# A change to a kernel

A Trainium2 kernel in Tile for eight cores. Each change is traced through the code before it is run; then its result is given, and at the end why.

## The inputs

From the reference program:

~~~python
D_MODEL = 1024
BATCH = 1
SEQ = 1024
DEPTH = 1
MLSTM_HEADS = 4
MLSTM_HEAD_DIM = D_MODEL // MLSTM_HEADS
MLSTM_WIDTH = MLSTM_HEADS * MLSTM_HEAD_DIM
MLSTM_CONV = 4
MLSTM_CHUNK = 128
ATTN_GROUPS = ((128, 1), (512, 4), (2048, 16))
ATTN_HEADS_PER_GROUP = 8
ATTN_HEAD_DIM = 64
ATTN_N_GROUPS = len(ATTN_GROUPS)
ATTN_HEADS = ATTN_N_GROUPS * ATTN_HEADS_PER_GROUP
ATTN_WIDTH = ATTN_HEADS * ATTN_HEAD_DIM
ATTN_OUT = ATTN_HEADS_PER_GROUP * ATTN_HEAD_DIM
ATTN_BLOCK = 128
N_BUCKETS = 32
MAX_DISTANCE = 2048
D_FF = -(-8 * D_MODEL // (3 * 256)) * 256
EPS = 1e-6
IN_SIZES = (MLSTM_WIDTH, MLSTM_WIDTH, MLSTM_WIDTH, 2 * MLSTM_HEADS, MLSTM_WIDTH,
            ATTN_WIDTH, ATTN_WIDTH, ATTN_WIDTH, 2 * D_MODEL)
IN_WIDTH = sum(IN_SIZES)
kernel_name = "hybrid_mlstm_dilated_swa_gated"
_drawn_inputs = setup_float32
def setup_float32(seed: int = 0) -> dict:
    key = jax.random.key(0)
    ks = jax.random.split(key, 20)
    nrm = lambda k, shape, scale: jax.random.normal(k, shape, jnp.float32) * scale
    x = jax.random.normal(ks[0], (BATCH, SEQ, D_MODEL), jnp.float32)
    norm_mix_g = 1.0 + nrm(ks[1], (DEPTH, D_MODEL), 0.02)
    w_in = nrm(ks[2], (DEPTH, D_MODEL, IN_WIDTH), D_MODEL ** -0.5)
    ig_bias = nrm(ks[3], (DEPTH, MLSTM_HEADS), 0.1)
    fg_bias = jnp.linspace(3.0, 6.0, MLSTM_HEADS, dtype=jnp.float32)[None] + nrm(ks[4], (DEPTH, MLSTM_HEADS), 0.1)
    b_gate_if = jnp.concatenate([ig_bias, fg_bias], axis=-1)
    conv_w = nrm(ks[5], (DEPTH, MLSTM_CONV, 2 * MLSTM_WIDTH), MLSTM_CONV ** -0.5)
    conv_b = nrm(ks[6], (DEPTH, 2 * MLSTM_WIDTH), 0.02)
    mlstm_norm_g = 1.0 + nrm(ks[7], (DEPTH, MLSTM_WIDTH), 0.02)
    w_proj_a = nrm(ks[8], (DEPTH, MLSTM_WIDTH, D_MODEL), MLSTM_WIDTH ** -0.5)
    w_proj_b = nrm(ks[9], (DEPTH, ATTN_OUT, D_MODEL), ATTN_OUT ** -0.5)
    w_out = nrm(ks[10], (DEPTH, D_MODEL, D_MODEL), D_MODEL ** -0.5)
    norm_ffn_g = 1.0 + nrm(ks[11], (DEPTH, D_MODEL), 0.02)
    w_gate = nrm(ks[12], (DEPTH, D_MODEL, D_FF), D_MODEL ** -0.5)
    w_up = nrm(ks[13], (DEPTH, D_MODEL, D_FF), D_MODEL ** -0.5)
    w_down = nrm(ks[14], (DEPTH, D_FF, D_MODEL), D_FF ** -0.5)
    rel_bias = nrm(ks[15], (N_BUCKETS, ATTN_HEADS), 0.5)
    norm_final_g = 1.0 + nrm(ks[16], (D_MODEL,), 0.02)
    return {"x": x, "norm_mix_g": norm_mix_g, "w_in": w_in, "b_gate_if": b_gate_if,
            "conv_w": conv_w, "conv_b": conv_b, "mlstm_norm_g": mlstm_norm_g,
            "w_proj_a": w_proj_a, "w_proj_b": w_proj_b, "w_out": w_out,
            "norm_ffn_g": norm_ffn_g, "w_gate": w_gate, "w_up": w_up, "w_down": w_down,
            "rel_bias": rel_bias, "norm_final_g": norm_final_g}
def setup_float32(seed=0):
    import zlib
    import numpy as np
    out = dict(_drawn_inputs(seed))
    spreads = {}
    factors = {'norm_mix_g': 4.859,
     'conv_b': 64.0,
     'mlstm_norm_g': 22.676,
     'norm_ffn_g': 10.653,
     'norm_final_g': 23.332}
    for name, (base, spread) in spreads.items():
        noise = np.random.default_rng([zlib.crc32(name.encode()), seed]).standard_normal(out[name].shape)
        drawn = base * np.exp(spread * noise) if base else spread * noise
        out[name] = __import__('jax').numpy.asarray(drawn.astype(out[name].dtype))
    for name, factor in factors.items():
        out[name] = (out[name] * factor).astype(out[name].dtype)
    return out
def setup_inputs():
    return {k: jnp.asarray(v).astype(jnp.bfloat16) for k, v in setup_float32(0).items()}
~~~

## The kernel

This version passes the check below. Parts that the changes do not touch are left out, as marked.

~~~python
import contextlib
import math
import ml_dtypes
import numpy as np
import concourse.bass as bass
import concourse.tile as tile
from concourse import mybir
from concourse.replica_groups import get_hbm_peer
BF = mybir.dt.bfloat16
F32 = mybir.dt.float32
ALU = mybir.AluOpType
ACTF = mybir.ActivationFunctionType
AX = mybir.AxisListType
S = 1024
D = 1024
# ... lines 16 to 23 left out
C_VA = 7176
# ... lines 25 to 27 left out
GROUPS = [list(range(8))]
# ... lines 29 to 52 left out
def _kernel(tc, ins, outs):
    nc = tc.nc
    x = ins["x"][0]
    w_in = ins["w_in"][0]
# ... lines 57 to 67 left out
    scr_v = nc.dram_tensor("scr_v", [1024, 128], BF)
    pid_s = nc.sync.partition_id()
# ... lines 70 to 72 left out
    def kx(ap):
        return ap.rearrange("(k p) c -> p k c", p=128)
    issued = []
    def wdma(out, in_):
        i = nc.sync.dma_start(out=out, in_=in_)
        if len(issued) >= 3:
            tc.add_manual_dep(
                i.ins, issued[-3].ins.name,
                mybir.DependencyInfo(mybir.DependencyClass.Sync, mybir.DependencyReason.DATA), reason="bounded queue",
            )
        issued.append(i)
    def wload(dst, src, kt):
        for k0 in range(0, kt, 2):
            wdma(dst[:, k0 : k0 + 2, :], kx(src[k0 * 128 : (k0 + 2) * 128, :]))
    with contextlib.ExitStack() as es:
        cpool = es.enter_context(tc.sbuf_pool(name="consts", bufs=1))
        wpool = es.enter_context(tc.sbuf_pool(name="wring", bufs=4))
        ps = es.enter_context(tc.psum_pool(name="ps", bufs=1))
        def psg(shape, dt=F32, name="g"):
            return ps.tile(shape, dt, tag="g", bufs=5, name=name)
        idb = cpool.tile([128, 128], BF, name="idb")
        idf = cpool.tile([128, 128], F32, name="idf")
        ones128 = cpool.tile([128, 128], F32, name="ones128")
        onb = cpool.tile([128, 128], BF, name="onb")
# ... lines 97 to 103 stand in the diff
        p1 = es.enter_context(contextlib.ExitStack())
        a1 = p1.enter_context(tc.sbuf_pool(name="a1", bufs=1))
        pH = es.enter_context(contextlib.ExitStack())
        aH = pH.enter_context(tc.sbuf_pool(name="aH", bufs=1, side="right"))
        p0 = es.enter_context(contextlib.ExitStack())
        a0 = p0.enter_context(tc.sbuf_pool(name="a0", bufs=1, side="right"))
# ... lines 110 to 114 left out
        wA = wpool.tile([128, KT, 768], BF, tag="w", name="wA")
        wB = wpool.tile([128, KT, 834], BF, tag="w", name="wB")
        wk, watt, wq = wA[:, :, 0:128], wA[:, :, 128:512], wA[:, :, 512:768]
        wv, wva, wo, wg = wB[:, :, 0:130], wB[:, :, 130:322], wB[:, :, 322:578], wB[:, :, 578:834]
        wif = aH.tile([128, KT, 8], BF, name="wif")
        own_s = pid_s * 128
        oth_s = (pid_s // 2) * 256 + 128 - (pid_s % 2) * 128
        nc.vector.memset(onb[:], 1.0)
        nc.vector.memset(ones128[:], 1.0)
        nc.scalar.dma_start(out=idb[:], in_=c_idb[:])
        nc.scalar.dma_start(out=gr[0:8, :], in_=ins["norm_mix_g"][0].rearrange("(k p) -> k p", p=128))
        nc.scalar.dma_start(out=gr[8:16, :], in_=ins["norm_ffn_g"][0].rearrange("(k p) -> k p", p=128))
        for t in range(8):
            nc.sync.dma_start(out=xts[t][:], in_=x[t * 128 : (t + 1) * 128, :])
            if t == 0:
                nc.scalar.dma_start(out=idf[:], in_=c_f32[:, 0:128])
        att_cols = ((C_KA, 0), (C_KA, 1), (C_QA, 0), (C_QA, 1), (C_QA, 2), (C_KA, 2))
        for j in (0, 1, 4, 5, 2, 3):
            base, g = att_cols[j]
            wdma(watt[:, :, 64 * j : 64 * j + 64], kx(w_in[:, bass.ds(pid_s * 64 + (base + 512 * g), 64)]))
        wdma(wk, kx(w_in[:, bass.ds(own_s + 1024, 128)]))
        nc.sync.dma_start(out=wif[:], in_=kx(w_in[:, C_IF : C_IF + 8]))
        for i, o in enumerate((own_s + 1024, own_s, oth_s)):
            nc.sync.dma_start(out=cpr[0:4, 128 * i : 128 * i + 128], in_=ins["conv_w"][0][:, bass.ds(o, 128)])
            nc.sync.dma_start(out=cpr[4:5, 128 * i : 128 * i + 128], in_=ins["conv_b"][:, bass.ds(o, 128)])
        wdma(wv[:, :, 0:128], kx(w_in[:, bass.ds(own_s + C_V, 128)]))
        nc.gpsimd.dma_start(out=tabr[:], in_=ins["rel_bias"][:, :].rearrange("b (g h) -> b g h", g=3))
        nc.gpsimd.dma_start(out=sel[:], in_=c_sel[:])
        hT = aH.tile([128, KT, S + 4], BF, name="hT")
        rb = aH.tile([128, S + 4], F32, name="rb")
        kraw = a1.tile([128, S + 4], BF, tag="kx", name="kraw")
        k_own = a1.tile([128, S], BF, name="k_own")
# ... lines 147 to 153 stand in the diff
        nc.gpsimd.memset(rb[:, 0:4], 0.0)
        nc.gpsimd.memset(kraw[:, 0:4], 0.0)
        bias2 = aH.tile([128, 64, 2], BF, name="bias2")
        nc.gpsimd.memset(bias2[:], NEG)
# ... lines 158 to 167 stand in the diff
        pgr = psg([128, 16], BF, name="pgr")
        nc.tensor.transpose(pgr[:], gr[:], idb[0:16, 0:16])
        nc.vector.tensor_copy(cols[:], pgr[:])
        ss = a1.tile([128, 8], F32, name="ss")
        rT = a1.tile([128, 8], F32, name="rT")
        def hts(k, a, n):
            return hT[:, k, 4 + a : 4 + a + n]
        def xsquare(t):
            junk = a0.tile([128, D], BF, tag="junk", bufs=1, name="junk")
            nc.scalar.activation(junk[:], xts[t][:], ACTF.Square, accum_out=ss[:, t : t + 1])
        def xquarter(qd):
            for h in range(2):
                pt = psg([128, 4, 256], BF, name="pt")
                for u in range(2):
                    for kk in range(4):
                        k = 4 * h + kk
                        nc.tensor.transpose(
                            pt[:, kk, u * 128 : (u + 1) * 128], xts[2 * qd + u][:, k * 128 : (k + 1) * 128], idb[:]
# ... lines 186 to 204 left out
        def kproj(n):
            pp = psg([128, 512], name="pk")
# ... lines 207 to 211 left out
        qA = aH.tile([128, S], BF, name="qA")
# ... lines 213 to 215 left out
        def attproj(j, n):
            sl = slice(n * 512, (n + 1) * 512)
            pp = psg([128, 512], name="patt")
# ... lines 219 to 224 left out
        def attevac(j, n, pp):
            sl = slice(n * 512, (n + 1) * 512)
# ... lines 227 to 273 left out
        bias01 = aH.tile([128, 2, 256], BF, name="bias01")
        b2tmp = aH.tile([128, 64], BF, name="b2tmp")
        for g in range(2):
            nc.sync.dma_start(
                out=bias01[:, g, :], in_=bass.AP(scr_f, 128 + 384 * g, [[1151, 128], [1, 256]])
            )
        for a in range(2):
            nc.sync.dma_start(
                out=b2tmp[64 * a : 64 * a + 64, :], in_=bass.AP(scr_f, 128 + 768, [[1151, 64], [1, 64]])
            )
        bif = a1.tile([128, 8], BF, name="bif")
        nc.sync.dma_start(out=bif[:], in_=ins["b_gate_if"][:, :].to_broadcast([128, 8]))
        tri = a1.tile([128, 128], F32, name="tri")
        nc.sync.dma_start(out=tri[:], in_=c_f32[:, 128:256])
        tmask = a1.tile([128, 2, 128], F32, name="tmask")
        nc.sync.dma_start(out=tmask[:].rearrange("p a b -> p (a b)"), in_=c_tm[:, bass.ds((pid_s % 2) * 256, 256)])
        gmb = a1.tile([128, 256], BF, name="gmb")
        for i, o in enumerate((oth_s, own_s)):
            nc.sync.dma_start(
                out=gmb[:, 128 * i : 128 * i + 128], in_=ins["mlstm_norm_g"][:, bass.ds(o, 128)].to_broadcast([128, 128])
# ... lines 294 to 300 stand in the diff
        wa = wpool.tile([128, 8, 1024], BF, tag="w", name="wa")
        wload(wa, ins["w_proj_a"][0], 8)
        wout = wpool.tile([128, 8, 1024], BF, tag="w", name="wout")
        wload(wout, ins["w_out"][0], 8)
        hq = aH.tile([128, KT, 4, 132], BF, name="hq")
        rbq = aH.tile([128, 4, 132], F32, name="rbq")
        for j in range(4):
            o = (pid_g % 2) * 128 + 256 * j
            nc.gpsimd.tensor_copy(hq[:, :, j, :], hT[:, :, bass.ds(o, 132)])
            nc.gpsimd.tensor_copy(rbq[:, j, :], rb[:, bass.ds(o, 132)])
        nc.gpsimd.memset(msgA[:], 0.0)
        pcv = psg([128, 3, 8], BF, name="pcv")
        ccv = a1.tile([128, 3, 8], F32, name="ccv")
        for c in range(3):
            nc.tensor.transpose(pcv[:, c, 0:5], cpr[:, c * 128 : (c + 1) * 128], idb[0:5, 0:5])
        nc.vector.tensor_copy(ccv[:, :, 0:5], pcv[:, :, 0:5])
        nc.vector.tensor_copy(wv[:, :, 128:129], wif[:, :, bass.ds(pid_v // 2, 1)])
        nc.vector.tensor_copy(wv[:, :, 129:130], wif[:, :, bass.ds(pid_v // 2 + 4, 1)])
# ... lines 319 to 322 left out
        a3 = pa3.enter_context(tc.sbuf_pool(name="a3", bufs=1, side="right", reuse_waits="tile"))
        Sx = []
        for l, c0 in enumerate((0, 128, 0, 512, 0)):
            sx = a3.tile([128, S - c0], F32, name=f"sx{l}")
            Sx.append((sx, c0))
        mx = a3.tile([128, S], F32, tag="f4", name="mx")
        mxb = a3.tile([128, S], BF, tag="h2", name="mxb")
        am = a3.tile([128, 8], BF, name="am")
# ... lines 331 to 337 stand in the diff
            sl = slice(n * 512, (n + 1) * 512)
            p = psg([128, 512], name="pS0")
            if l == 0:
                for t in range(4):
                    ks = slice((n * 4 + t) * 128, (n * 4 + t + 1) * 128)
                    nc.tensor.matmul(
                        p[:, t * 128 : (t + 1) * 128], lhsT=k01[0:64, ks], rhs=qA[0:64, ks], start=True, stop=True
                    )
                nc.vector.tensor_tensor(
                    Sx[0][0][:, sl].rearrange("p (t i) -> p t i", t=4), p[:].rearrange("p (t i) -> p t i", t=4),
                    bias01[:, 0, 0:128].unsqueeze(1).to_broadcast([128, 4, 128]), ALU.add,
                )
            elif l == 1:
                ts = [t for t in range(4) if n * 4 + t > 0]
                for t in ts:
                    T = n * 4 + t
                    nc.tensor.matmul(
                        p[:, t * 128 : (t + 1) * 128], lhsT=k01[0:64, (T - 1) * 128 : T * 128],
                        rhs=qA[0:64, T * 128 : (T + 1) * 128], start=True, stop=True,
                    )
                f = ts[0] * 128
                nc.vector.tensor_tensor(
                    Sx[1][0][:, n * 512 + f - 128 : n * 512 + 384].rearrange("p (t i) -> p t i", i=128),
                    p[:, f:512].rearrange("p (t i) -> p t i", i=128),
                    bias01[:, 0, 128:256].unsqueeze(1).to_broadcast([128, len(ts), 128]), ALU.add,
                )
            elif l in (2, 3):
                dn_ = l - 2
                ks = slice((n - dn_) * 512, (n - dn_ + 1) * 512)
                for r in range(4):
# ... lines 368 to 382 stand in the diff
                        p[:].rearrange("p (i b a) -> p b i a", b=8, a=2)[:, b, :, :],
                        lhsT=k2[:, b * 128 : (b + 1) * 128],
                        rhs=qC[:, sl].rearrange("p (i b a) -> p b i a", b=8, a=2)[:, b, :, :],
                        start=(b == 0), stop=False, skip_group_check=True,
                    )
                addbias(
                    p[:].rearrange("p (i b a) -> p i b a", b=8, a=2),
                    bias2[:, n * 32 : (n + 1) * 32, :].unsqueeze(2).to_broadcast([128, 32, 8, 2]),
                )
                nc.scalar.copy(Sx[4][0][:, sl], p[:])
        def premax(n):
            a0_, b0_ = n * 512, (n + 1) * 512
            sl = slice(a0_, b0_)
            nc.vector.tensor_tensor(mx[:, sl], Sx[0][0][:, sl], Sx[2][0][:, sl], ALU.max)
            lo = max(a0_, 128)
            nc.vector.tensor_tensor(mx[:, lo:b0_], mx[:, lo:b0_], Sx[1][0][:, lo - 128 : b0_ - 128], ALU.max)
            if n == 1:
                nc.vector.tensor_tensor(mx[:, sl], mx[:, sl], Sx[3][0][:], ALU.max)
        def lastmax(n):
            sl = slice(n * 512, (n + 1) * 512)
# ... lines 403 to 408 left out
        P = []
        for sx, c0 in Sx:
            P.append(sx[:].bitcast(BF)[:, 0 : S - c0])
        def soft(n):
            a0_, b0_ = n * 512, (n + 1) * 512
            Ab = psg([128, 512], name="Ab")
            for t in range(4):
                nc.tensor.matmul(
                    Ab[:, t * 128 : (t + 1) * 128], lhsT=am[:, 4 * n + t : 4 * n + t + 1].to_broadcast([128, 128]),
                    rhs=idb[:], start=True, stop=True,
                )
            Abs = a3.tile([128, 512], F32, tag="abs", bufs=1, name="Abs")
            nc.scalar.copy(Abs[:], Ab[:])
            for l in (0, 1, 2, 3, 4):
                sx, c0 = Sx[l]
                lo = max(a0_, c0)
                if lo >= b0_:
                    continue
                if l == 4:
                    nc.gpsimd.tensor_tensor(sx[:, a0_:b0_], sx[:, a0_:b0_], Abs[:], ALU.subtract)
                else:
                    nc.vector.tensor_tensor(
                        sx[:, lo - c0 : b0_ - c0], sx[:, lo - c0 : b0_ - c0], Ab[:, lo - a0_ :], ALU.subtract
                    )
        def softexp(n):
            a0_, b0_ = n * 512, (n + 1) * 512
            for l in range(5):
                sx, c0 = Sx[l]
                lo = max(a0_, c0)
                if lo >= b0_:
                    continue
                nc.scalar.activation(P[l][:, lo - c0 : b0_ - c0], sx[:, lo - c0 : b0_ - c0], ACTF.Exp)
        ifp = a1.tile([128, 8, 2], F32, name="ifp")
        def vproj(ts):
            for t in ts:
                pv = psg([128, 130], name="pv")
                for k in range(KT):
# ... lines 446 to 459 stand in the diff
        def qproj(c):
            for jj in range(2):
                pp = psg([128, 264], name="pq")
                for k in range(KT):
                    nc.tensor.matmul(
                        pp[:], lhsT=wq[:, k, c * 128 : (c + 1) * 128],
# ... lines 466 to 468 left out
                ppv = pp[:].rearrange("p (j t) -> p j t", j=2).unsqueeze(1)
                nc.vector.tensor_tensor(
                    qraw[:, bass.ds(par_v if c == 0 else 1 - par_v, 1), 2 * jj : 2 * jj + 2, :], ppv,
                    rbq[:, 2 * jj : 2 * jj + 2, :].unsqueeze(1), ALU.mult,
                )
        def kconv(n):
            pc = psg([128, 512], name="pc")
            for j in range(4):
                nc.tensor.matmul(
                    pc[:], lhsT=dg[:, 0, j, :], rhs=kraw[:, 1 + j + 512 * n : 513 + j + 512 * n],
                    start=(j == 0), stop=(j == 3),
                )
            nc.scalar.activation(k_own[:, n * 512 : (n + 1) * 512], pc[:], ACTF.Silu, bias=ccv[:, 0, 4:5])
        def qconv(c):
            pc = psg([128, 4, 128], name="pcq")
            for j in range(4):
                nc.tensor.matmul(
                    pc[:], lhsT=dg[:, 1 + c, j, :], rhs=qraw[:, c, :, 1 + j : 129 + j], start=(j == 0), stop=(j == 3)
                )
            nc.scalar.activation(qT[c][:], pc[:], ACTF.Silu, bias=ccv[:, 1 + c, 4:5])
        def own(src, name):
            o = a1.tile([128, 4], F32, name=name)
            nc.vector.tensor_copy(
                o[:].unsqueeze(2), src[:].rearrange("q (j p) -> q j p", p=2)[:, :, bass.ds(pid_v % 2, 1)]
            )
            return o
        def a2a(i, dst, src):
# ... lines 496 to 502 stand in the diff
        premax(0)
        kproj(1)
        score(4, 0)
        lastmax(0)
# ... lines 507 to 514 left out
        nc.vector.tensor_copy(bifs[:, 0:1], bif[:, bass.ds(pid_v // 2, 1)])
        nc.vector.tensor_copy(bifs[:, 1:2], bif[:, bass.ds(pid_v // 2 + 4, 1)])
        ig = a1.tile([128, 8], F32, name="ig")
        fg = a1.tile([128, 8], F32, name="fg")
        fe = a1.tile([128, 8], F32, name="fe")
        nc.vector.tensor_scalar(fg[:], ifp[:, :, 1], bifs[:, 1:2], None, ALU.add)
        nc.vector.tensor_scalar(ig[:], ifp[:, :, 0], bifs[:, 0:1], None, ALU.add)
# ... lines 522 to 529 stand in the diff
        nc.vector.scalar_tensor_tensor(lf[:], fg[:], 0.0, fe[:], ALU.min, ALU.subtract)
        kconv(0)
        kconv(1)
        for arm in tc.SwitchCoreId([mybir.EngineType.Pool], n=128):
            nbr = get_hbm_peer(arm.pa)
            assert nbr.peer_dma_mask.bit_count() == 16
            for i, (dst, src) in enumerate(((k_oth[:], k_own[:]), (v_oth[:], v_own[:]))):
                cc1.remote_dma(
                    dst, src, remote_sem=cc1.sems[3 + i], pid=nbr.peer_pid, routing_id=nbr.peer_routing_id,
                    dma_engine_mask=nbr.peer_dma_mask,
                )
        xown = a1.tile([128, S + 4], BF, tag="kx", name="xown")
        nc.gpsimd.dma_start(out=xown[:, 0:D], in_=x[bass.ds(pid_g * 128, 128), :])
# ... lines 543 to 550 left out
        nc.vector.tensor_tensor_scan(carry[:, 1:8], ones128[:, 0:7], tot[:, 0:7], 0.0, ALU.mult, ALU.add)
        Bt = a1.tile([128, 8], F32, name="Bt")
        nc.vector.tensor_tensor(Bt[:], pB[:, 0:8], carry[:], ALU.add)
        av = a1.tile([128, 8], F32, name="av")
        nc.vector.tensor_tensor(av[:], ig[:], Bt[:], ALU.subtract)
# ... lines 556 to 558 left out
        nc.tensor.transpose(paT[:], av[:], idf[:])
# ... lines 560 to 562 left out
        nc.vector.tensor_tensor_scan(cm[:], ones128[0:8, :], aT[:], -1e30, ALU.mult, ALU.max)
        vaproj(range(0, 3))
        pt1 = psg([1, 8], name="pt1")
        nc.tensor.transpose(pt1[:], cm[:, 127:128], idf[0:8, 0:8])
        tm = a1.tile([1, 8], F32, name="tm")
        nc.vector.memset(tm[:], 0.0)
# ... lines 569 to 595 stand in the diff
        nc.vector.tensor_copy(Mt[:], pM[:])
# ... lines 597 to 604 stand in the diff
        so = a1.tile([128, 4, 256], F32, name="so")
        par_a = pid_a % 2
        def oproj(j):
            po = psg([128, 256], name="po")
            for k in range(KT):
                nc.tensor.matmul(po[:], lhsT=hq[:, k, j, 4:132], rhs=wo[:, k, :], start=(k == 0), stop=(k == KT - 1))
            sov = so[:, j, :].rearrange("p (c t) -> p c t", c=2)
            for c in range(2):
                nc.scalar.activation(
# ... lines 614 to 628 stand in the diff
                nc.tensor.matmul(
                    pp[:], lhsT=wg[:, k, i * 128 : (i + 1) * 128], rhs=hts(k, n * 512, 512),
                    start=(k == 0), stop=(k == KT - 1),
# ... lines 632 to 663 stand in the diff
            for vs, c0, c1 in ((v_own, 128, 257), (v_oth, 0, 128)):
                for i in range(2 * j + 2):
                    o = (j - i // 2) * 128
                    nc.tensor.matmul(
                        pN[:, c0:c1], lhsT=Ws[i][:, o : o + 128], rhs=vs[:, i, 0 : c1 - c0], start=(i == 0), stop=(i == 2 * j + 1)
                    )
            st = a1.tile([128, 6], F32, tag="bst", bufs=2, name="bst")
            mv = a1.tile([128, 2], F32, tag="bmv", bufs=2, name="bmv")
            dn = a1.tile([128, 1], F32, tag="dn", bufs=2, name="dn")
            rs = a1.tile([128, 1], F32, tag="rs", bufs=2, name="rs")
            nc.vector.scalar_tensor_tensor(dn[:], pN[:, 256:257], -1.0, emo[:, j : j + 1], ALU.mult, ALU.max)
            nc.vector.bn_stats(st[:], pN[:, 0:256])
            nc.vector.tensor_tensor(dn[:], pN[:, 256:257], dn[:], ALU.max)
            nc.vector.bn_aggr(mv[:], st[:])
            nc.vector.reciprocal(dn[:], dn[:])
            nc.vector.scalar_tensor_tensor(rs[:], mv[:, 1:2], dn[:], dn[:], ALU.mult, ALU.mult)
            nc.vector.tensor_scalar(rs[:], rs[:], EPS, None, ALU.add)
            t1 = a1.tile([128, 256], F32, tag="t1", bufs=2, name="t1")
            nc.vector.scalar_tensor_tensor(t1[:], pN[:, 0:256], mv[:, 0:1], so[:, j, :], ALU.subtract, ALU.mult)
            nc.gpsimd.tensor_tensor(rs[:], rs[:], nhalf[:, 0:1], ALU.pow)
            nc.gpsimd.tensor_tensor(rs[:], rs[:], dn[:], ALU.mult)
            ya = a1.tile([128, 256], BF, tag="ya", bufs=2, name="ya")
            nc.scalar.mul(ya[:], t1[:], rs[:])
            yas[j] = ya
        def hsend(j):
            pt = psg([128, 2, 128], BF, name="pya")
            for c in range(2):
                nc.tensor.transpose(pt[:, c, :], yas[j][:, c * 128 : (c + 1) * 128], idb[:])
            nc.vector.tensor_copy(
                msgA[:, 2 * j : 2 * j + 2, :, :].rearrange("p s c t -> p s (c t)")[:, bass.ds(pid_v % 2, 1), :],
                pt[:].rearrange("p c t -> p (c t)").unsqueeze(1),
            )
        O = ps.tile([128, S], F32, tag="o", bufs=1, name="O")
# ... lines 697 to 708 stand in the diff
        def attout(n):
            sl = slice(n * 512, (n + 1) * 512)
# ... lines 711 to 782 stand in the diff
        pH.close()
        p1.close()
        aw = es.enter_context(tc.sbuf_pool(name="aw", bufs=1, side="right", reuse_waits="tile"))
# ... lines 786 to 801 stand in the diff
            n = 8 if c < 2 else 6
            t_ = wpool.tile([128, n, 1024], BF, tag="w", name=f"wd{c}")
            wload(t_, ins["w_down"][0][c * 1024 : c * 1024 + n * 128, :], n)
            wd.append(t_)
        nc.gpsimd.dma_start(out=gfb[:], in_=ins["norm_final_g"][:].unsqueeze(0).to_broadcast([128, D]))
        cc2 = es.enter_context(
            tc.collective(replica_groups=GROUPS, shared_outs=[e[:] for e in every], sems=4)
        )
        ybf = a2.tile([128, 4, 128], BF, name="ybf")
        ryv = ryb[:].rearrange("p (j a) c -> p a j c", a=2)
        nc.vector.tensor_copy(ybf[0:64, :, :], ryv[:, 0, :, :])
        nc.vector.tensor_copy(ybf[64:128, :, :], ryv[:, 1, :, :])
        yaT = a2.tile([128, 4, 256], BF, name="yaT")
# ... lines 815 to 821 stand in the diff
                c = i * 4 + j
                for k in range(4):
                    nc.tensor.matmul(
# ... lines 825 to 831 stand in the diff
            rA[:].rearrange("p (h q) c t -> p h (q c) t", q=2)[:, :, bass.ds(1 + pid_v % 2, 1), :],
        )
        nc.vector.tensor_copy(
            yaT[:, :, 128:256].unsqueeze(2),
            rA[:].rearrange("p (h q) c t -> p h (q c) t", q=2)[:, :, bass.ds((pid_v % 2) * 3, 1), :],
        )
        for i in range(4):
            pa = psg([128, 2, 128], name="pa")
            for j in range(2):
                c = i * 2 + j
                for k in range(8):
                    nc.tensor.matmul(
# ... lines 844 to 850 stand in the diff
        x1T = a2.tile([128, 8, 128], F32, tag="x1T", name="x1T")
        hfT = a2.tile([128, 8, 128], BF, name="hfT")
        sq = a2.tile([128, 8, 128], BF, name="sq")
        for i in range(4):
# ... lines 855 to 861 left out
            s2 = slice(2 * i, 2 * i + 2)
            nc.vector.scalar_tensor_tensor(x1T[:, s2, :], px[:], 0.5, xoT[:, s2, :], ALU.mult, ALU.add)
            nc.vector.tensor_tensor(
                hfT[:, s2, :], x1T[:, s2, :], cols[:, 8 + 2 * i : 10 + 2 * i].unsqueeze(2).to_broadcast([128, 2, 128]), ALU.mult
            )
            nc.scalar.activation(sq[:, s2, :], x1T[:, s2, :], ACTF.Square)
# ... lines 868 to 924 left out
        for n in range(2):
            sl = slice(n * 512, (n + 1) * 512)
# ... lines 927 to 932 left out
        for i in range(4):
            sl = slice(i * 256, (i + 1) * 256)
            ob = a2.tile([128, 256], BF, name=f"ob{i}")
            nc.vector.scalar_tensor_tensor(ob[:], x2[:, sl], r3[:], gfb[:, sl], ALU.mult, ALU.mult)
            inc = cc2.remote_dma_broadcast_einops(
                every[i][:], ob[:], remote_sem=cc2.sems[i], repeat="R P F -> S P R F"
            )
            cc2.wait_inc(cc2.sems[i], inc, acquire=[every[i][:]])
# ... lines 941 to 944 left out
~~~

## The check

Each version is built for the chip and then run in the instruction-level simulator with its race detector on. The run must end, and the outputs must be finite and agree with the reference within bounds. A version can fail by a data race, a semaphore race, a deadlock, NaN or inf, wrong values, a read of memory that it has not written, or a refusal by the build. The simulator fills memory that was never written with NaN and refuses most reads of bytes that still belong to an earlier tile. Tile gives a tile its slot at its first write; tiles of one tag take their slots in the order in which the code first writes them, while other ready work may be reordered; a deadlock over slots is found when the kernel is built.

## Change 1, to the kernel above

~~~diff
--- before.py
+++ after.py
@@ -97,7 +97,7 @@
         nhalf = cpool.tile([128, 4], F32, name="nhalf")
         cols = cpool.tile([128, 16], F32, name="cols")
         xoT = cpool.tile([128, KT, 128], BF, name="xoT")
-        rG = cpool.tile([128, 8, 2, 128], BF, name="rG")
+        rG = cpool.tile([128, 2, 8, 128], BF, name="rG")
         rA = cpool.tile([128, 8, 2, 128], BF, name="rA")
         ryb = cpool.tile([64, 8, 128], BF, name="ryb")
         wb = cpool.tile([128, 4, D], BF, name="wb")
@@ -147,7 +147,8 @@
         k_oth = a1.tile([128, S], BF, name="k_oth")
         v_own = a1.tile([128, 8, 129], BF, name="v_own")
         v_oth = a1.tile([128, 8, 129], BF, name="v_oth")
-        va = aH.tile([128, 3, 8, 128], BF, name="va")
+        va = aH.tile([128, 8, 256], BF, name="va")
+        va12 = aH.tile([128, 2, 8, 128], BF, name="va12")
         msgA = a1.tile([128, 8, 2, 128], BF, name="msgA")
         nc.gpsimd.memset(nhalf[:], -0.5)
         nc.gpsimd.memset(hT[:, :, 0:4], 0.0)
@@ -158,10 +159,11 @@
         nc.gpsimd.memset(v_own[:, :, 128:129], 1.0)
         cc1 = p1.enter_context(
             tc.collective(
-                replica_groups=GROUPS, shared_outs=[rG[:], rA[:], ryb[:], k_oth[:], v_oth[:]], sems=5
+                replica_groups=GROUPS, shared_outs=[rG[:], rA[:], ryb[:], k_oth[:], v_oth[:]], sems=6
             )
         )
-        nc.gpsimd.memset(va[:, :, :, 64:128], 1.0)
+        nc.gpsimd.memset(va[:, :, 192:256], 1.0)
+        nc.gpsimd.memset(va12[:, :, :, 64:128], 1.0)
         warm = psg([128, 128], name="warm")
         for i in range(20):
             nc.tensor.matmul(warm[:], lhsT=onb[:], rhs=onb[:], start=True, stop=True)
@@ -294,7 +296,7 @@
             )
         wdma(wq, kx(w_in[:, bass.ds((pid_s // 2) * 256, 256)]))
         for g in range(3):
-            wdma(wva[:, :, 64 * g : 64 + 64 * g], kx(w_in[:, bass.ds(pid_s * 64 + (C_VA + 512 * g), 64)]))
+            wdma(wva[:, :, 64 * ((g + 2) % 3) : 64 + 64 * ((g + 2) % 3)], kx(w_in[:, bass.ds(pid_s * 64 + (C_VA + 512 * g), 64)]))
         wdma(wo, kx(w_in[:, bass.ds((pid_s // 2) * 256 + C_O, 256)]))
         wdma(wg, kx(w_in[:, bass.ds(pid_s * 256 + C_G, 256)]))
         wload(wb, ins["w_proj_b"][0], 4)
@@ -331,7 +333,7 @@
         dg = a1.tile([128, 3, 4, 128], BF, name="dg")
         def diags(c):
             for j in range(4):
-                nc.scalar.mul(dg[:, c, j, :], idb[:], ccv[:, c, j : j + 1])
+                nc.gpsimd.tensor_scalar(dg[:, c, j, :], idb[:], ccv[:, c, j : j + 1], None, ALU.mult)
         def addbias(p, bias):
             nc.tensor.matmul(p, lhsT=idb[:], rhs=bias, start=False, stop=True, skip_group_check=True)
         def score(l, n):
@@ -368,15 +370,14 @@
                     nc.tensor.matmul(
                         p[:].rearrange("p (i r) -> p r i", r=4)[:, r, :],
                         lhsT=k01[64:128, ks].rearrange("p (i r) -> p r i", r=4)[:, r, :],
-                        rhs=qA[64:128, sl].rearrange("p (i r) -> p r i", r=4)[:, r, :],
-                        start=(r == 0), stop=False, skip_group_check=True,
+                        rhs=qA[64:128, sl].rearrange("p (i r) -> p r i", r=4)[:, r, :], start=True, stop=True,
                     )
                 c0 = Sx[l][1]
-                addbias(
+                nc.vector.tensor_tensor(
+                    Sx[l][0][:, n * 512 - c0 : (n + 1) * 512 - c0].rearrange("p (i r) -> p i r", r=4),
                     p[:].rearrange("p (i r) -> p i r", r=4),
-                    bias01[:, 1, dn_ * 128 : dn_ * 128 + 128].unsqueeze(2).to_broadcast([128, 128, 4]),
-                )
-                nc.scalar.copy(Sx[l][0][:, n * 512 - c0 : (n + 1) * 512 - c0], p[:])
+                    bias01[:, 1, dn_ * 128 : dn_ * 128 + 128].unsqueeze(2).to_broadcast([128, 128, 4]), ALU.add,
+                )
             else:
                 for b in range(8):
                     nc.tensor.matmul(
@@ -446,14 +447,12 @@
                     nc.tensor.matmul(pv[:], lhsT=hts(k, t * 128, 128), rhs=wv[:, k, :], start=(k == 0), stop=(k == KT - 1))
                 nc.scalar.mul(v_own[:, t, 0:128], pv[:, 0:128], rT[:, t : t + 1])
                 nc.vector.tensor_scalar(ifp[:, t, :], pv[:, 128:130], rT[:, t : t + 1], None, ALU.mult)
-        v12 = a3.tile([128, 8, 128], BF, tag="h2", name="v12")
         def vaproj(ts):
             for t in ts:
                 pv = psg([128, 192], name="pva")
                 for k in range(KT):
                     nc.tensor.matmul(pv[:], lhsT=hts(k, t * 128, 128), rhs=wva[:, k, :], start=(k == 0), stop=(k == KT - 1))
-                nc.scalar.mul(va[:, 0, t, 0:64], pv[:, 0:64], rT[:, t : t + 1])
-                nc.scalar.mul(v12[:, t, :], pv[:, 64:192], rT[:, t : t + 1])
+                nc.scalar.mul(va[:, t, 0:192], pv[:], rT[:, t : t + 1])
         qraw = a1.tile([128, 2, 4, 132], BF, name="qraw")
         qT = [a1.tile([128, 4, 128], BF, name=f"qT{c}") for c in range(2)]
         par_v = pid_v % 2
@@ -496,7 +495,8 @@
             return cc1.remote_dma_broadcast_einops(dst, src, remote_sem=cc1.sems[i], rearrange="R P S F -> S P R F")
         for l in range(3):
             score(l, 0)
-        diags(0)
+        for c in range(3):
+            diags(c)
         kproj(0)
         for l in range(4):
             score(l, 1)
@@ -522,8 +522,6 @@
         nc.scalar.activation(fe[:], fg[:], ACTF.Abs)
         nc.scalar.activation(fe[:], fe[:], ACTF.Exp, scale=-1.0)
         nc.scalar.activation(fe[:], fe[:], ACTF.Ln, bias=1.0)
-        diags(1)
-        diags(2)
         qproj(0)
         soft(0)
         lf = a1.tile([128, 8], F32, name="lf")
@@ -569,27 +567,13 @@
         nc.vector.tensor_copy(tm[:, 1:8], pt1[:, 0:7])
         tmc = a1.tile([1, 8], F32, name="tmc")
         nc.vector.tensor_tensor_scan(tmc[:], ones128[0:1, 0:8], tm[:], 0.0, ALU.mult, ALU.max)
-        softexp(0)
-        vaproj(range(3, 6))
+        vaproj(range(3, 5))
         pt2 = psg([8, 1], name="pt2")
         nc.tensor.transpose(pt2[:], tmc[:], idf[0:1, 0:1])
         pm = a1.tile([8, 1], F32, name="pm")
         nc.vector.tensor_copy(pm[:], pt2[:])
         Mrow = a1.tile([8, 128], F32, name="Mrow")
         nc.vector.tensor_scalar(Mrow[:], cm[:], pm[:], 0.0, ALU.max, ALU.max)
-        soft(1)
-        vaproj(range(6, 8))
-        nc.sync.dma_start(out=scr_v[:].rearrange("(t p) c -> p t c", p=128), in_=v12[:])
-        for n in range(2):
-            nc.sync.dma_start(
-                out=va[:, 1, :, 0:64].rearrange("p (r n) c -> p r n c", n=2)[:, :, n, :],
-                in_=bass.AP(scr_v, 512 * 128 * n, [[512, 128], [128, 4], [1, 64]]),
-            )
-        for a in range(2):
-            nc.sync.dma_start(
-                out=va[64 * a : 64 * a + 64, 2, :, 0:64],
-                in_=bass.AP(scr_v, 128 * a + 64, [[16 * 128, 64], [256, 8], [1, 64]]),
-            )
         pM = psg([128, 8], name="pM")
         nc.tensor.transpose(pM[:], Mrow[:], idf[0:8, 0:8])
         Mt = a1.tile([128, 8], F32, name="Mt")
@@ -597,8 +581,37 @@
         Mo = own(Mt, "Mo")
         em = a1.tile([128, 8], F32, name="em")
         nc.vector.tensor_tensor(em[:], Bt[:], Mt[:], ALU.add)
+        vaproj(range(5, 8))
+        soft(1)
+        nc.sync.dma_start(out=scr_v[:].rearrange("(t p) c -> p t c", p=128), in_=va[:, :, 0:128])
+        for n in range(2):
+            nc.sync.dma_start(
+                out=va12[:, 0, :, 0:64].rearrange("p (r n) c -> p r n c", n=2)[:, :, n, :],
+                in_=bass.AP(scr_v, 512 * 128 * n, [[512, 128], [128, 4], [1, 64]]),
+            )
+        for a in range(2):
+            nc.sync.dma_start(
+                out=va12[64 * a : 64 * a + 64, 1, :, 0:64],
+                in_=bass.AP(scr_v, 128 * a + 64, [[16 * 128, 64], [256, 8], [1, 64]]),
+            )
+        gu = []
+        wd = []
+        def load_gu(c, pool, **kw):
+            n = 512 if c < 5 else 256
+            t_ = pool.tile([128, 8, 2, n], BF, name=f"gu{c}", **kw)
+            wload(t_[:, :, 0, :], ins["w_gate"][0][:, c * 512 : c * 512 + n], 8)
+            wload(t_[:, :, 1, :], ins["w_up"][0][:, c * 512 : c * 512 + n], 8)
+            gu.append(t_)
+        load_gu(0, wpool, tag="w")
+        Mb = ps.tile([128, 512], F32, tag="mb", bufs=1, name="Mb")
+        for j in range(4):
+            nc.tensor.matmul(
+                Mb[:, j * 128 : (j + 1) * 128], lhsT=Mo[:, j : j + 1].to_broadcast([128, 128]), rhs=idf[:],
+                start=True, stop=True,
+            )
+        softexp(0)
         nc.scalar.activation(em[:], em[:], ACTF.Exp, scale=-1.0)
-        softexp(1)
+        emo = own(em, "emo")
         rTo = own(rT, "rTo")
         nc.vector.tensor_scalar(rTo[:], rTo[:], 0.5, None, ALU.mult)
         nc.vector.tensor_scalar(gmb[:], gmb[:], 0.5, None, ALU.mult)
@@ -614,15 +627,7 @@
                     sov[:, bass.ds(1 - par_a if c == 0 else par_a, 1), :], po[:, c * 128 : (c + 1) * 128].unsqueeze(1),
                     ACTF.Tanh, scale=rTo[:, j : j + 1],
                 )
-        oproj(0)
-        Mb = ps.tile([128, 512], F32, tag="mb", bufs=1, name="Mb")
-        for j in range(4):
-            nc.tensor.matmul(
-                Mb[:, j * 128 : (j + 1) * 128], lhsT=Mo[:, j : j + 1].to_broadcast([128, 128]), rhs=idf[:],
-                start=True, stop=True,
-            )
-        emo = own(em, "emo")
-        msgG = a1.tile([128, 8, 2, 128], BF, name="msgG")
+        msgG = a1.tile([128, 2, 8, 128], BF, name="msgG")
         def gproj(i, n):
             pp = psg([128, 512], name="pg")
             for k in range(KT):
@@ -632,32 +637,31 @@
                 )
             nc.vector.scalar_tensor_tensor(pp[:], pp[:], 0.5, rbs(n), ALU.mult, ALU.mult)
             nc.scalar.activation(
-                msgG[:, 4 * n : 4 * n + 4, i, :], pp[:].rearrange("p (t c) -> p t c", t=4), ACTF.Tanh
+                msgG[:, i, 4 * n : 4 * n + 4, :], pp[:].rearrange("p (t c) -> p t c", t=4), ACTF.Tanh
             )
         Ws = []
-        Mds = {}
+        def wexp(j0):
+            Md = a1.tile([128, 2, 128], F32, tag="Md", bufs=2, name="Md")
+            nc.vector.tensor_tensor(
+                Md[:], Mb[:, j0 * 128 : (j0 + 1) * 128].unsqueeze(1).to_broadcast([128, 2, 128]), tmask[:], ALU.add
+            )
+            n = (4 - j0) * 128
+            for i in (2 * j0, 2 * j0 + 1):
+                W = a1.tile([128, n], BF, name=f"W{i}")
+                nc.scalar.activation(W[:, 0:128], Md[:, i % 2, :], ACTF.Exp, bias=av[:, i : i + 1], scale=-1.0)
+                if n > 128:
+                    nc.scalar.activation(W[:, 128:n], Mb[:, (j0 + 1) * 128 :], ACTF.Exp, bias=av[:, i : i + 1], scale=-1.0)
+                Ws.append(W)
         def wblock(i):
             j0 = i // 2
             n = (4 - j0) * 128
-            if i % 2 == 0:
-                Md = a1.tile([128, 2, 128], F32, tag="Md", bufs=2, name="Md")
-                nc.vector.tensor_tensor(
-                    Md[:], Mb[:, j0 * 128 : (j0 + 1) * 128].unsqueeze(1).to_broadcast([128, 2, 128]), tmask[:], ALU.add
-                )
-                Mds[j0] = Md
             pS = psg([128, 512], name="pSm")
             for c in range(2):
                 nc.tensor.matmul(
                     pS[:, 0:n], lhsT=(k_own, k_oth)[c][:, i * 128 : (i + 1) * 128],
                     rhs=qT[c][:, j0:4, :].rearrange("p j t -> p (j t)"), start=(c == 0), stop=(c == 1),
                 )
-            E = a1.tile([128, 512], BF, tag="E", bufs=2, name="E")
-            nc.scalar.activation(E[:, 0:128], Mds[j0][:, i % 2, :], ACTF.Exp, bias=av[:, i : i + 1], scale=-1.0)
-            if n > 128:
-                nc.scalar.activation(E[:, 128:n], Mb[:, (j0 + 1) * 128 :], ACTF.Exp, bias=av[:, i : i + 1], scale=-1.0)
-            W = a1.tile([128, n], BF, name=f"W{i}")
-            nc.vector.scalar_tensor_tensor(W[:], pS[:, 0:n], 1.0 / 16, E[:, 0:n], ALU.mult, ALU.mult)
-            Ws.append(W)
+            nc.vector.scalar_tensor_tensor(Ws[i][:], pS[:, 0:n], 1.0 / 16, Ws[i][:], ALU.mult, ALU.mult)
         yas = {}
         def hblock(j):
             pN = psg([128, 257], name="pN")
@@ -697,12 +701,12 @@
         def attout0():
             for T in range(8):
                 nc.tensor.matmul(
-                    O[:, T * 128 : (T + 1) * 128], lhsT=va[:, 0, T, :], rhs=P[0][:, T * 128 : (T + 1) * 128],
+                    O[:, T * 128 : (T + 1) * 128], lhsT=va[:, T, 128:256], rhs=P[0][:, T * 128 : (T + 1) * 128],
                     start=(T % 4 == 0), stop=False, skip_group_check=True,
                 )
             for T in range(1, 8):
                 nc.tensor.matmul(
-                    O[:, T * 128 : (T + 1) * 128], lhsT=va[:, 0, T - 1, :], rhs=P[1][:, (T - 1) * 128 : T * 128],
+                    O[:, T * 128 : (T + 1) * 128], lhsT=va[:, T - 1, 128:256], rhs=P[1][:, (T - 1) * 128 : T * 128],
                     start=False, stop=False, skip_group_check=True,
                 )
         ybT = a3.tile([64, 8, 128], BF, name="ybT")
@@ -711,72 +715,82 @@
             ov = O[:, sl].rearrange("p (i r) -> p r i", r=4)
             for r in range(4):
                 nc.tensor.matmul(
-                    ov[:, r, :], lhsT=va[:, 1, 2 * r + n, :], rhs=P[2][:, sl].rearrange("p (i r) -> p r i", r=4)[:, r, :],
+                    ov[:, r, :], lhsT=va12[:, 0, 2 * r + n, :], rhs=P[2][:, sl].rearrange("p (i r) -> p r i", r=4)[:, r, :],
                     start=False, stop=False, skip_group_check=True,
                 )
                 if n == 1:
                     nc.tensor.matmul(
-                        ov[:, r, :], lhsT=va[:, 1, 2 * r, :], rhs=P[3].rearrange("p (i r) -> p r i", r=4)[:, r, :],
+                        ov[:, r, :], lhsT=va12[:, 0, 2 * r, :], rhs=P[3].rearrange("p (i r) -> p r i", r=4)[:, r, :],
                         start=False, stop=False, skip_group_check=True,
                     )
             for b in range(8):
                 nc.tensor.matmul(
-                    O[:, sl].rearrange("p (i b a) -> p b i a", b=8, a=2)[:, b, :, :], lhsT=va[:, 2, b, :],
+                    O[:, sl].rearrange("p (i b a) -> p b i a", b=8, a=2)[:, b, :, :], lhsT=va12[:, 1, b, :],
                     rhs=P[4][:, sl].rearrange("p (i b a) -> p b i a", b=8, a=2)[:, b, :, :],
                     start=False, stop=(b == 7), skip_group_check=True,
                 )
-        def attfin(n):
-            sl = slice(n * 512, (n + 1) * 512)
-            rl = a3.tile([64, 512], F32, tag="abs", bufs=1, name="rl")
-            nc.vector.reciprocal(rl[:], O[64:128, sl])
-            nc.vector.tensor_tensor(
-                ybT[:, 4 * n : 4 * n + 4, :].rearrange("p t c -> p (t c)"), O[0:64, sl], rl[:], ALU.mult
-            )
+        rl = a3.tile([64, S], F32, tag="f4", name="rl")
+        def attfin():
+            for n in range(2):
+                nc.scalar.activation(rl[:, n * 512 : (n + 1) * 512], O[64:128, n * 512 : (n + 1) * 512], ACTF.Ln)
+            for n in range(2):
+                sl = slice(n * 512, (n + 1) * 512)
+                nc.scalar.activation(rl[:, sl], rl[:, sl], ACTF.Exp, scale=-1.0)
+                nc.vector.tensor_tensor(
+                    ybT[:, 4 * n : 4 * n + 4, :].rearrange("p t c -> p (t c)"), O[0:64, sl], rl[:, sl], ALU.mult
+                )
         cc1.wait_inc(cc1.sems[3], 16, acquire=[k_oth[:]])
         cc1.wait_inc(cc1.sems[4], 16, acquire=[v_oth[:]])
+        wexp(0)
+        oproj(0)
         oproj(1)
+        softexp(1)
+        wexp(1)
+        oproj(2)
         wblock(0)
-        oproj(2)
+        oproj(3)
         wblock(1)
-        oproj(3)
         for jj in range(2):
             nc.vector.scalar_tensor_tensor(
                 so[:, 2 * jj : 2 * jj + 2, :], so[:, 2 * jj : 2 * jj + 2, :], 1.0,
                 gmb[:].unsqueeze(1).to_broadcast([128, 2, 256]), ALU.add, ALU.mult,
             )
+        attout0()
+        wexp(2)
         wblock(2)
+        wexp(3)
+        wblock(3)
+        attout(0)
+        hblock(0)
+        attout(1)
+        attfin()
+        wblock(4)
+        wblock(5)
+        hblock(1)
         gproj(0, 0)
-        wblock(3)
-        hblock(0)
-        attout0()
-        wblock(4)
-        attout(0)
-        attfin(0)
-        hblock(1)
         hsend(0)
-        wblock(5)
-        attout(1)
-        attfin(1)
+        wblock(6)
+        wblock(7)
+        hblock(2)
+        gproj(0, 1)
         inc_yb = a2a(2, ryb[:], ybT[:])
-        wblock(6)
         hsend(1)
-        gproj(0, 1)
-        hblock(2)
-        wblock(7)
+        hblock(3)
+        inc_g0 = a2a(0, rG[:, 0], msgG[:, 0])
         gproj(1, 0)
         hsend(2)
-        hblock(3)
         gproj(1, 1)
+        hsend(3)
+        inc_ya = a2a(1, rA[:].rearrange("p s a c -> p s (a c)"), msgA[:].rearrange("p s a c -> p s (a c)"))
+        inc_g1 = a2a(5, rG[:, 1], msgG[:, 1])
         pxo = psg([128, 8, 128], BF, name="pxo")
         for k in range(8):
             nc.tensor.transpose(pxo[:, k, :], xown[:, k * 128 : (k + 1) * 128], idb[:])
-        hsend(3)
         nc.scalar.copy(xoT[:], pxo[:])
-        inc_ya = a2a(1, rA[:].rearrange("p s a c -> p s (a c)"), msgA[:].rearrange("p s a c -> p s (a c)"))
-        inc_g = a2a(0, rG[:].rearrange("p s a c -> p s (a c)"), msgG[:].rearrange("p s a c -> p s (a c)"))
         cc1.wait_inc(cc1.sems[2], inc_yb, acquire=[ryb[:]])
+        cc1.wait_inc(cc1.sems[0], inc_g0, acquire=[rG[:, 0]])
         cc1.wait_inc(cc1.sems[1], inc_ya, acquire=[rA[:]])
-        cc1.wait_inc(cc1.sems[0], inc_g, acquire=[rG[:]])
+        cc1.wait_inc(cc1.sems[5], inc_g1, acquire=[rG[:, 1]])
         dmy = cpool.tile([128, 4], F32, name="dmy")
         nc.scalar.activation(dmy[:], nhalf[:], ACTF.Silu)
         pa3.close()
@@ -786,16 +800,7 @@
         a2 = es.enter_context(tc.sbuf_pool(name="a2", bufs=1, reuse_waits="tile"))
         every = [a2.tile([128, 8, 256], BF, name=f"every{i}") for i in range(4)]
         gfb = aw.tile([128, D], BF, name="gfb")
-        gu = []
-        wd = []
-        def load_gu(c, pool, **kw):
-            n = 512 if c < 5 else 256
-            t_ = pool.tile([128, 8, 2, n], BF, name=f"gu{c}", **kw)
-            wload(t_[:, :, 0, :], ins["w_gate"][0][:, c * 512 : c * 512 + n], 8)
-            wload(t_[:, :, 1, :], ins["w_up"][0][:, c * 512 : c * 512 + n], 8)
-            gu.append(t_)
-        for c in range(2):
-            load_gu(c, wpool, tag="w")
+        load_gu(1, wpool, tag="w")
         for c in range(2, 6):
             load_gu(c, aw)
         for c in range(3):
@@ -815,7 +820,7 @@
         yaV = yaT[:].rearrange("p h (c t) -> p (h c) t", c=2)
         mT = a2.tile([128, 8, 128], BF, name="mT")
         tbs = []
-        rGv = rG[:].rearrange("p s i t -> p (s i) t")
+        rGv = rG[:].rearrange("p i s t -> p s i t")
         for i in range(2):
             pb = psg([128, 4, 128], name="pb")
             for j in range(4):
@@ -825,7 +830,10 @@
                         pb[:, j, :], lhsT=wb[:, k, c * 128 : (c + 1) * 128], rhs=ybf[:, k, :], start=(k == 0), stop=(k == 3)
                     )
             tb = a2.tile([128, 4, 128], F32, tag="tb", bufs=2, name="tb")
-            nc.vector.scalar_tensor_tensor(tb[:], rGv[:, 8 + 4 * i : 12 + 4 * i, :], 1.0, pb[:], ALU.add, ALU.mult)
+            nc.vector.scalar_tensor_tensor(
+                tb[:].rearrange("p (s i) t -> p s i t", i=2), rGv[:, 4 + 2 * i : 6 + 2 * i, :, :], 1.0,
+                pb[:].rearrange("p (s i) t -> p s i t", i=2), ALU.add, ALU.mult,
+            )
             tbs.append(tb)
         nc.vector.tensor_copy(
             yaT[:, :, 0:128].unsqueeze(2),
@@ -844,7 +852,7 @@
                         pa[:, j, :], lhsT=wa[:, k, c * 128 : (c + 1) * 128], rhs=yaV[:, k, :], start=(k == 0), stop=(k == 7)
                     )
             ta = a2.tile([128, 2, 128], F32, tag="ta", bufs=2, name="ta")
-            nc.vector.scalar_tensor_tensor(ta[:], rGv[:, 2 * i : 2 * i + 2, :], 1.0, pa[:], ALU.add, ALU.mult)
+            nc.vector.scalar_tensor_tensor(ta[:], rGv[:, i, :, :], 1.0, pa[:], ALU.add, ALU.mult)
             nc.vector.tensor_tensor(
                 mT[:, 2 * i : 2 * i + 2, :], ta[:], tbs[i // 2][:, 2 * (i % 2) : 2 * (i % 2) + 2, :], ALU.add
             )
~~~

### Trace

1. Hunks in order.
   - `rG` becomes `[128, 2, 8, 128]`.
   - `va` becomes `[128, 8, 256]` and `va12` `[128, 2, 8, 128]` is new. `sems=6`; the memsets move to `va[:, :, 192:256]` and `va12[:, :, :, 64:128]`.
   - The `wva` column slots rotate.
   - `diags` goes to GpSimd, all three calls early.
   - `score` 2/3 uses closed matmuls and a VectorE add.
   - `v12` is gone; `vaproj` writes `va[:, t, 0:192]`.
   - `soft(1)`, `softexp`, the `scr_v` DMAs, `load_gu(0)`, `Mb` and `emo` move.
   - `msgG` is relaid; `wexp` is split from `wblock`, and tag `E` goes.
   - `attout` operands are renamed; `attfin` uses Ln/Exp with `rl` in tag `f4`.
   - The tail is reordered, the gate exchange is split over sems 0 and 5, and `rGv` readers change.

2. V columns. For g=0,1,2, `(g + 2) % 3` gives 2,0,1. So `wva` 0:64 is group 1, 64:128 is group 2 and 128:192 is group 0. `va[:, t, 0:192]` carries the same order, and 192:256 stays 1.0. `attout0` takes `va[:, T, 128:256]`: group 0 values, then ones, so O rows 64:128 hold the denominator. `scr_v` receives `va[:, :, 0:128]`, groups 1 and 2, the same two that `v12` held. The calls `range(0,3)`, `range(3,5)` and `range(5,8)` cover t=0..7, and the DMA is written after the last.

3. `va12` reads. For n=1 the destination `va12[:, 0, :, 0:64]` taken at `(r n)` is `[128,4,64]`. The source offset 65536 with row step 512 is token 512+4p+r, landing in slot 2r+1. `attout(1)` reads slot `2 * r + n`. For group 2, offset `128 * a + 64` picks columns 64:128 into `va12[:, 1]`, read as `va12[:, 1, b, :]`. Columns 64:128 come from the memset. All bytes have a writer under the new name.

4. `score(2, n)` and `score(3, 1)`. Does a second `start=True` damage the earlier r? The Trainium skill's PSUM page says `first_mm` clears bits over the bank, not data. The four r write disjoint columns, each complete in one matmul, with nothing added later: r=0 columns 0,4,..., r=3 columns 3,7,.... The add has one PSUM input `p`, one SBUF bias and `[128,128,4]` on each side. For l=3, n=1, c0=512 the output is 0:512. Legal and equal in value.

5. `diags`. `ccv[:, c, j : j + 1]` is a `[128,1]` F32 SBUF scalar, `idb` is SBUF and `dg` is SBUF, so GpSimd touches no PSUM. `ccv` is copied from `pcv` in an earlier line. The products are the same.

6. In-place exponentials. Is bf16 output laid on fp32 not yet read? For `Sx[0]`, `softexp(0)` reads bytes 0:2048 and writes 0:1024; `soft(1)` touches 2048:4096. `softexp(1)` reads 2048:4096 and writes 1024:2048, after `softexp(0)` consumed them. For `Sx[1]`, n=1 reads 1536:3584 and writes 768:1792; output element 384+m ends at byte 770+2m while its input starts at 1536+4m, so writes trail reads. `softexp(1)` precedes `attout0()`, which reads all of `P[0]`. No stale half.

7. Ring tag `w`, four slots: `wA`, `wB`, `wa`, `wout`, then `gu0` on `wA`'s slot. Readers of `wA` are `attproj`, `kproj` and `qproj`. No printed line after `load_gu(0)` calls them; `qproj(1)` falls in left-out lines, and everything between `load_gu(0)` and `wblock(0)`, which needs `qT`, is printed without it. So it precedes the load and the release can happen. `gu1` takes `wB`'s slot; `wB`'s last readers, `oproj` and `gproj`, are ahead of `load_gu(1)`. The bounded-queue edges point only to earlier DMAs. `gu = []` runs once, so `gu[0]` stays first.

8. `wexp`. j0=0: n=512, `Mb[:, 128:]` is 384 = n-128. j0=1: n=384, 256 columns. j0=3: n=128, one exp. Appending gives Ws 0..7 in order. `wblock(0)` follows `wexp(0)`, `wblock(2)` follows `wexp(1)`, and `wblock(4)` and above follow `wexp(3)`. The in-place multiply reads PSUM `pS` and SBUF `Ws[i]`, elementwise on the same addresses. `hblock(0)` needs W0,W1; `hblock(1)` W0..3; `hblock(2)` W0..5; `hblock(3)` W0..7; each is written ahead. `Mb` is filled from `Mo`, defined above it, and `emo` follows the exp of `em`.

9. Tag `ya`, bufs=2. `hblock(2)` reuses `ya0`; `hsend(0)` stands before it. `hblock(3)` reuses `ya1`; `hsend(1)` stands before it. Tag `Md` with two slots is consumed within each `wexp`. No slot cycle. PSUM stays five `g` banks, one `mb` and two for `O`: eight.

10. `attfin`. `rl` `[64, S]` F32 is 4096 B, same as `mx` in `f4`; `mx` serves the maxima, all before `soft(1)`, so `rl`'s first write waits on a finished tile. Both Ln reads come after `attout(1)`. Could Ln see 0? The former reciprocal of the same rows had the same requirement, and the rows are sums of exponentials with the same operands, so exp(-ln s) is 1/s within the table error. Exp error of up to 165 ULP fp32, by the ScalarE page, is small beside bf16 `ybT`. Each half's multiply follows its Exp.

11. Space at the `a3` phase: `aH` gains 8192-6144 = 2048 B, `a1` loses `E`, 2×1024 = 2048 B, and `a3` keeps `h2` at 2048 and `f4` at 4096. Net zero. In the earlier `a0` phase the static pools give the same net.

12. Gate exchange. Is `msgG[:, 0]` complete when sent? `gproj(0,0)` and `gproj(0,1)` stand before `a2a(0, rG[:, 0], msgG[:, 0])`, and both `gproj(1,*)` before `a2a(5, ...)`. The sent view is `[128,8,128]`, P S F, as the pattern needs. Later tanh writes go to `msgG[:, 1]`, disjoint bytes. Semaphores: gates 0 and 5, `ya` 1, `yb` 2, pair copies 3 and 4; indices fit `sems=6` and none has two uses. Every send stands before the waits on 2, 0, 1, 5, so no core waits ahead of its own send.

13. Gate reads. Old flat index 8+4i..12+4i is s=4+2i..6+2i with both halves; the new slice with `(s i)` keeps that order. Old `2 * i : 2 * i + 2` is s=i, both halves; new `rGv[:, i, :, :]` is `[128,2,128]`. Both halves are acquired before these reads.

14. Weighing: no fault followed from any step. The riskiest new access is the split remote write into `rG[:, 0]` and `rG[:, 1]`; `acquire=[rG[:, 0]]` and `acquire=[rG[:, 1]]` on separate semaphores close it, with some doubt about how the builder treats a part of a shared output. Next is `gu0` on `wA`'s slot, closed by the order of `qproj`. The forecast is a pass.

Verdict before the run: it passes the check (chance of passing: 87 in 100).

### Result

The version was refused by the build.

~~~text
AssertionError: scalar_tensor_tensor: in0 lowers to [[2048, 128], [128, 2], [1024, 2], [1, 128]], which has 3 free dimensions of more than one element; the compiler back end takes at most two besides the partition dimension (contiguous dimensions merge: slice or rearrange the operand so that they do, or issue one scalar_tensor_tensor per outer index) (the compiler back end: "ScalarTensorTensor instruction requires 2D or 3D inputs")
~~~

## Trying a fix

The message refuses `in0` of a `scalar_tensor_tensor`: three free dimensions, `[128, 2], [1024, 2], [1, 128]`, where two are allowed. `rG` is now `[128, 2, 8, 128]`, so a row has 2048 elements, a step in `i` is 1024 and a step in `s` is 128. The `tb` line slices `rGv[:, 4 + 2 * i : 6 + 2 * i, :, :]`: two `s`, two `i`, 128 `t`. None of these merge: the run of 128 in `t` is followed by a step of 1024 in `i`, and the step of 128 in `s` is not 2 × 1024. The old layout kept `(s i)` contiguous. The relaid `rG` with this `tb` read sets the fault off. The `ta` read fixes `s` and keeps two dimensions. A repair must issue one instruction per `s`. Restoring the old layout would interleave the two halves that the split exchange sends separately, so the reader is the place to mend.

~~~diff
--- before.py
+++ after.py
@@ -831,8 +831,9 @@
                     )
             tb = a2.tile([128, 4, 128], F32, tag="tb", bufs=2, name="tb")
-            nc.vector.scalar_tensor_tensor(
-                tb[:].rearrange("p (s i) t -> p s i t", i=2), rGv[:, 4 + 2 * i : 6 + 2 * i, :, :], 1.0,
-                pb[:].rearrange("p (s i) t -> p s i t", i=2), ALU.add, ALU.mult,
-            )
+            for s_ in range(2):
+                nc.vector.scalar_tensor_tensor(
+                    tb[:, 2 * s_ : 2 * s_ + 2, :], rGv[:, 4 + 2 * i + s_, :, :], 1.0,
+                    pb[:, 2 * s_ : 2 * s_ + 2, :], ALU.add, ALU.mult,
+                )
             tbs.append(tb)
         nc.vector.tensor_copy(
~~~

Each new instruction reads `[1024, 2], [1, 128]` from `rG`, and contiguous halves of `pb` and `tb`, so all operands fit in two free dimensions. `s_` 0 and 1 cover the four columns in the old order: slot 2 * s_ + i of `tb` takes gate source 4 + 2 * i of the outer loop plus `s_`. Space and tile order are unchanged. The build stopped while tracing this line, so scheduling, the partial acquires of `rG` and the race check remain untested; the trace's steps on them still look sound. Chance of passing: 86 in 100.

The patched version passed the check.

The run confirms that the build accepts the two reads and that the values hold in the simulator; the patched version was not run on a chip. It cures the fault for the check and keeps the new layout and the split exchange, for two VectorE instructions in place of one in each pass of `i`. "A repair must issue one instruction per `s`" is too strong: one per gate half also leaves two free dimensions.

## Why change 1 failed

The deciding rule comes from the build's own message: every operand of `scalar_tensor_tensor` may keep two free dimensions after contiguous ones merge. A rearranged view such as `rGv` moves no data, so the tile's stored order, together with the order in which the view lists the dimensions, decides what merges. Before the change the tile stored `s` and the gate half next to each other, so the flat slice `8 + 4 * i : 12 + 4 * i` merged with `t` into one run of 512 elements.

On a chip. The build refuses this version, so no program exists and nothing reaches a chip.

The trace in hindsight. Step 13 stopped short of the deciding count. It says the new slice "with `(s i)` keeps that order", which is true of the values, but it never formed the steps of the operand. The assumption was that a view equal in elements is also an operand the instruction can take.

Step 4 counted shapes for the new `tensor_tensor` and called it legal, but the same count was not made for the `scalar_tensor_tensor`.

Step 14 ranked the split remote write as the riskiest access and left doubt over a partial acquire. The patched version keeps both and passed. The byte ranges in step 6 and the space totals in step 11 recount correctly.

To carry over. When a tile's dimensions are reordered and its readers go through a rearranged view, write each reader's step and count list and merge what is contiguous. For `scalar_tensor_tensor`, check that every operand keeps at most two free dimensions, besides checking that the elements match.
